# A change to a kernel

A Trainium2 kernel in Tile. Each change is traced through the code before it is run; then its result is given, and at the end why.

## The inputs

From the reference program:

~~~python
D_MODEL = 1024
BATCH = 1
SEQ = 512
DEPTH = 2
GRID_W = 64
CTX_LEN = 256
N_MIXERS = 2
N_HEADS = 16
HEAD_DIM = D_MODEL // N_HEADS
NA_KH = 8
NA_KW = 16
NA_QCB = NA_KW
NA_KCB = 2 * NA_KW
WA_KV_HEADS = 4
WA_GROUPS = N_HEADS // WA_KV_HEADS
WA_WINDOW = 128
WA_BLOCK = 128
D_FF = 2816
FFN_RES = 0.5
ROPE_BASE = 10000.0
N_MOD = 9
ALPHA = (2 * DEPTH) ** 0.25
BETA = (8 * DEPTH) ** -0.25
LN_EPS = 1e-5
NEG_INF = -1e30
N_NA_LAYERS = (DEPTH + 1) // 2
N_WA_LAYERS = DEPTH // 2
kernel_name = "hybrid_natten_swa_macaron_deepnorm"
_drawn_inputs = setup_inputs
def setup_inputs(seed: int = 0) -> dict:
    key = jax.random.key(seed)
    ks = jax.random.split(key, 16)
    f32 = jnp.float32
    dq = N_HEADS * HEAD_DIM
    dkv = WA_KV_HEADS * HEAD_DIM
    def nrm(k, shape, s):
        return jax.random.normal(k, shape, f32) * s
    return {
        "x": nrm(ks[0], (BATCH, SEQ, D_MODEL), 1.0),
        "c": nrm(ks[1], (BATCH, D_MODEL), 1.0),
        "ctx": nrm(ks[2], (BATCH, CTX_LEN, D_MODEL), 1.0),
        "c_ctx": nrm(ks[3], (D_MODEL,), 1.0),
        "w_mod": nrm(ks[4], (DEPTH, D_MODEL, N_MOD * D_MODEL), 0.5 * D_MODEL ** -0.5),
        "b_mod": nrm(ks[5], (DEPTH, N_MOD * D_MODEL), 0.02),
        "ln_g": 1.0 + nrm(ks[6], (DEPTH, 3, D_MODEL), 0.02),
        "ln_b": nrm(ks[7], (DEPTH, 3, D_MODEL), 0.02),
        "ffn_w_in": nrm(ks[8], (DEPTH, 2, D_MODEL, 2 * D_FF), D_MODEL ** -0.5),
        "ffn_w_out": nrm(ks[9], (DEPTH, 2, D_FF, D_MODEL), BETA * D_FF ** -0.5),
        "na_w_qkv": nrm(ks[10], (N_NA_LAYERS, D_MODEL, 3 * dq), D_MODEL ** -0.5),
        "na_w_o": nrm(ks[11], (N_NA_LAYERS, dq, D_MODEL), BETA * dq ** -0.5),
        "na_rpb": nrm(ks[12], (N_NA_LAYERS, N_HEADS, 2 * NA_KH - 1, 2 * NA_KW - 1), 0.1),
        "wa_w_qkv": nrm(ks[13], (N_WA_LAYERS, D_MODEL, dq + 2 * dkv), D_MODEL ** -0.5),
        "wa_w_o": nrm(ks[14], (N_WA_LAYERS, dq, D_MODEL), BETA * dq ** -0.5),
        "wa_sinks": nrm(ks[15], (N_WA_LAYERS, N_HEADS), 0.5),
    }
def setup_inputs(seed=0):
    import zlib
    import numpy as np
    out = dict(_drawn_inputs(seed))
    spreads = {}
    factors = {'ctx': 165.672, 'b_mod': 8.0, 'na_rpb': 58.878, 'wa_sinks': 178.929, 'c_ctx': 3.771}
    for name, (base, spread) in spreads.items():
        noise = np.random.default_rng([zlib.crc32(name.encode()), seed]).standard_normal(out[name].shape)
        drawn = base * np.exp(spread * noise) if base else spread * noise
        out[name] = __import__('jax').numpy.asarray(drawn.astype(out[name].dtype))
    for name, factor in factors.items():
        out[name] = (out[name] * factor).astype(out[name].dtype)
    return out
~~~

## The kernel

This version passes the check below. Parts that the changes do not touch are left out, as marked.

~~~python
import math
from contextlib import ExitStack
import concourse.bass as bass
import concourse.tile as tile
from concourse import mybir
from concourse._compat import with_exitstack
F32 = mybir.dt.float32
F32R = mybir.dt.float32r
BF16 = mybir.dt.bfloat16
I32 = mybir.dt.int32
AF = mybir.ActivationFunctionType
ALU = mybir.AluOpType
AX = mybir.AxisListType
PSUM = bass.MemoryType.PSUM
DRAM = bass.MemoryType.DRAM
P = 128
D = 1024
DT = D // P
NL = 512
NC = 256
NT = NL + NC
FF = 2816
NF = FF // P
NCH = NF // 2
EPS = 1e-5
ALPHA = 4.0 ** 0.25
BIG = 1e30
NH = 16
SLABS = 12
RING = 8
RAWS = 5
RW = 63
@with_exitstack
def hybrid_kernel(ctx: ExitStack, tc: tile.TileContext, h0, cc, crow, wmod, wmodt, bmod, lnp, wst,
                  rpbp, nmask, sinks, ropec, rmat, ident, wmask, out):
    nc = tc.nc
    cp = ctx.enter_context(tc.tile_pool(name="cp", bufs=1))
    rp = ctx.enter_context(tc.tile_pool(name="rp", bufs=1))
    wp = ctx.enter_context(tc.tile_pool(name="wp", bufs=1))
    tp = ctx.enter_context(tc.tile_pool(name="tp", bufs=1))
    pp = ctx.enter_context(tc.tile_pool(name="pp", bufs=1, space=PSUM))
    dp = ctx.enter_context(tc.tile_pool(name="dp", bufs=1, space=DRAM))
    banks = {"mm": 2, "s": 2, "c": 2, "t": 1, "o": 1}
    def bank(tag, nm):
        return pp.tile([P, 512], F32, tag=tag, name=nm, bufs=banks[tag])
    def t2(nm, tag="t2"):
        return tp.tile([P, 512], F32, tag=tag, name=nm, bufs={"t2": 6, "ln": 2, "sl": 2}[tag])
    c_sb = cp.tile([P, DT, 32], F32, name="c_sb")
    nc.sync.dma_start(c_sb[:], cc[:])
    idn = cp.tile([P, P], F32, name="idn")
    nc.scalar.dma_start(idn[:], ident[:])
    sel = cp.tile([P, 2], F32, name="sel")
    nc.vector.tensor_reduce(out=sel[:], in_=idn[:].rearrange("p (j s) -> p s j", j=4)[:, 0:2, :], axis=AX.X, op=ALU.add)
    bmod_sb = cp.tile([P, 2, 72], F32, name="bmod_sb")
    nc.scalar.dma_start(bmod_sb[:], bmod[:])
    lnp_sb = cp.tile([P, 2, 6, DT], F32, name="lnp_sb")
    nmask_sb = cp.tile([P, 3, 32], F32, name="nmask_sb")
    nsink = cp.tile([P, NH], F32, name="nsink")
    rm_sb = cp.tile([P, P], F32, name="rm_sb")
    onesd = cp.tile([P, P], F32, name="onesd")
    nc.vector.memset(onesd[:], 1.0 / D)
    zero = cp.tile([P, 4], F32, name="zero")
    nc.vector.memset(zero[:], 0.0)
    mod = [cp.tile([P, 72, 2], F32, name=f"mod{i}") for i in range(2)]
    nc.vector.memset(mod[1][:], 0.0)
    nc.scalar.activation(c_sb[:], c_sb[:], AF.Silu)
    z = [rp.tile([P, NT], F32, name=f"z{d}") for d in range(DT)]
    zl = [t[:, 0:NL] for t in z]
    zspare = rp.tile([P, NL], F32, name="zspare")
    uh = [rp.tile([P, NT], F32R, name=f"uh{d}") for d in range(DT)]
    ul = [rp.tile([P, NT], F32R, name=f"ul{d}") for d in range(DT)]
    def zt(d, c0, c1):
        return zl[d][:, c0:c1] if c1 <= NL else z[d][:, c0:c1]
    wpos, loaded = [0], [None]
    def flat_or_tiles(t, src):
        return t[:] if len(src.shape) == 2 else t[:].rearrange("p (k c) -> p k c", c=P)
    def raw_quarter(src, nm):
        raw = wp.tile([P, 512], F32, tag="wr", name=f"wr{nm}", bufs=RAWS)
        loaded[0] = nc.sync.dma_start(flat_or_tiles(raw, src), src)
        return raw
    def ring_pair(nm):
        return [wp.tile([P, 512], F32R, tag=f"w{x}", name=f"w{x}{nm}", bufs=RING) for x in "hl"]
    def split_w(hi, lo, src, mem=None, eng=nc.gpsimd, y=None):
        nc.scalar.copy(hi[:], src[:])
        if mem is None:
            x = eng.tensor_tensor(out=lo[:], in0=src[:], in1=hi[:].bitcast(F32), op=ALU.subtract)
            if eng is nc.vector:
                behind(x, y)
        else:
            nc.scalar.activation(lo[:], src[:], AF.Copy, scale=-1.0)
            nc.gpsimd.dma_start(flat_or_tiles(lo, mem), mem, accum_op=ALU.add)
    ph, phase_of = {}, [None, ExitStack()]
    def phase(x):
        if phase_of[0] != x:
            phase_of[1].close()
            ph.clear()
            phase_of[0] = x
            ph[x] = phase_of[1].enter_context(tc.tile_pool(name=f"ph{x}", bufs=1, reuse_waits="tile"))
    def wunit(slabs=False, again=None, adding=False):
        i = wpos[0] if again is None else again
        if again is None:
            wpos[0] += 1
        hs, ls = [], []
        for q in range(4):
            nm = f"{i}_{q}" + ("" if again is None else "b")
            mem = wst[i, :, q * 512:(q + 1) * 512]
            raw = raw_quarter(mem, nm)
            if slabs:
                hi, lo = [ph[slabs].tile([P, 512], F32R, tag="slab", name=f"w{x}{nm}", bufs={"S": SLABS, "L": 16}[slabs])
                          for x in "hl"]
            else:
                hi, lo = ring_pair(nm)
            split_w(hi, lo, raw, mem if adding else None)
            hs.append(hi)
            ls.append(lo)
        return hs, ls
    def kw(w, k, c0, c1):
        return [t[k // 2][:, k % 2 * 256 + c0:k % 2 * 256 + c1] for t in w]
    def rw(w, i, c0, c1):
        return [t[c0 // 256][:, i * 256 + c0 % 256:i * 256 + c0 % 256 + c1 - c0] for t in w]
    last_pe, agenda = [None], {}
    def at(point):
        for f in agenda.pop(point, ()):
            f()
    def mm3(ps, a, b, first, last):
        nc.tensor.matmul(ps, a[0], b[0], start=first, stop=False)
        nc.tensor.matmul(ps, a[0], b[1], start=False, stop=False)
        last_pe[0] = nc.tensor.matmul(ps, a[1], b[0], start=False, stop=last)
    def mmk(ps, w, m0, c0, c1, k0=0):
        for k in range(DT):
            kk = (k + k0) % DT
            mm3(ps, kw(w, kk, m0, m0 + P), [t[kk][:, c0:c1] for t in (uh, ul)], k == 0, k == DT - 1)
    def gemv(layer, ch, pieces, tag):
        nm = f"{layer}_{ch}"
        ps = bank(tag, f"gm{nm}")
        kt = 0
        for t in pieces:
            for j in range(t.shape[1]):
# ... lines 139 to 141 left out
                kt += 1
        ev = t2(f"gev{nm}")
        nc.scalar.copy(ev[:], ps[:])
        pt = bank(tag, f"gt{nm}")
        for j in range(4):
            nc.tensor.matmul(pt[:, 2 * j:2 * j + 2], ev[:, j * P:(j + 1) * P], sel[:], start=True, stop=True)
        for a in range(2):
            t = ch * 2 + 8 * a if ch < 4 else ch * 4 + 2 * a
            nc.vector.tensor_tensor(out=mod[layer][:, t:t + 2, :], in0=pt[:, 4 * a:4 * a + 4].rearrange("p (t s) -> p t s", s=2),
                                    in1=bmod_sb[:, layer, t:t + 2, None].broadcast_to([P, 2, 2]), op=ALU.add)
    bg, last, last_exp, wtq = [], [None], [None], [0]
    def gemv_dve(layer, *ranges):
        def products(t, half, cb, out, junk):
            wtq[0] += 1
            nm = f"wt{layer}_{t}_{half}"
            if phase_of[0] != "T":
                w = t2(nm)
            else:
                w = zspare if wtq[0] % 4 == 0 else t2(nm, "ln") if wtq[0] % 4 == 2 else \
                    ph["T"].tile([P, 512], F32, tag="wt", name=nm, bufs=2)
            nc.sync.dma_start(w[:], wmodt[layer, t, half])
            for st in sorted(out):
                x = nc.vector.tensor_tensor_reduce(out=junk[:], in0=w[:], in1=cb[st], scale=1.0, scalar=0.0,
                                                   op0=ALU.mult, op1=ALU.add, accum_out=out[st])
                behind(x, last[0])
                yield
        def rows_of_c(t0, half, streams):
            res = {}
            for st in streams:
                res[st] = t2(f"cr{layer}_{t0}_{half}_{st}")
                nc.sync.dma_start(res[st][:], crow[st, half:half + 1, :].broadcast_to([P, 512]))
            return res
        def steps():
            junk = t2(f"jk{layer}_{ranges[0][0]}", "ln")
            legs = [(r, half) for i, r in enumerate(ranges) for half in ((0, 1), (1, 0))[i % 2]]
            cb, now, ahead = {}, None, None
            for i, ((t0, t1, streams), half) in enumerate(legs):
                if i % 2 == 0:
                    acc = tp.tile([P, 48, 2, 2], F32, tag="gacc", name=f"ga{layer}_{t0}", bufs=1)[:, 0:t1 - t0]
                if half != now:
                    raws = ahead or rows_of_c(t0, half, streams)
                    now, cb, ahead = half, {}, None
                    for st in raws:
                        cb[st] = bank("ot"[st], f"cb{layer}_{t0}_{half}_{st}")[:]
                        behind(nc.scalar.activation(cb[st], raws[st][:], AF.Silu), last_exp[0])
                for t in range(t0, t1):
                    if t == t1 - 1 and i + 1 < len(legs) and legs[i + 1][1] != now:
                        ahead = rows_of_c(legs[i + 1][0][0], legs[i + 1][1], legs[i + 1][0][2])
                    yield from products(t, half, cb, {st: acc[:, t - t0, half, st:st + 1] for st in streams}, junk)
                if i % 2:
                    n = len(streams)
                    nc.vector.tensor_tensor(out=acc[:, :, 0, 0:n], in0=acc[:, :, 0, 0:n], in1=acc[:, :, 1, 0:n], op=ALU.add)
                    nc.vector.tensor_tensor(out=mod[layer][:, t0:t1, 0:n], in0=acc[:, :, 0, 0:n],
                                            in1=bmod_sb[:, layer, t0:t1, None].broadcast_to([P, t1 - t0, n]), op=ALU.add)
        bg.append((sum(2 * len(st) * (t1 - t0) for t0, t1, st in ranges), steps()))
    pace = [0.0, 0.0]
    def tick():
        pace[1] += pace[0]
        while bg and pace[1] >= 1:
            pace[1] -= 1
            if next(bg[0][1], "end") == "end":
                bg.pop(0)
    def mvec(layer, m):
        return mod[layer][:, m * 8:m * 8 + 8, :]
    def derive(layer, ln, mlayer, m, q=None):
        nm = f"{layer}_{ln}_{mlayer}_{m}_{q}"
        sl = slice(0, DT) if q is None else slice(q * 2, q * 2 + 2)
        n = sl.stop - sl.start
        sc = cp.tile([P, n, 2], F32, name=f"sc{nm}")
# ... lines 211 to 213 left out
        bi = cp.tile([P, n, 2], F32, name=f"bi{nm}")
# ... lines 215 to 219 left out
        ag = cp.tile([P, DT], F32, name=f"ag{nm}")
        ab = cp.tile([P, DT], F32, name=f"ab{nm}")
# ... lines 222 to 224 left out
    def gate(layer, m, w):
        gt = cp.tile([P, DT, 2], F32, name=f"gt{layer}_{m}")
        nc.vector.tensor_scalar(out=gt[:], in0=mvec(layer, m), scalar1=w, scalar2=None, op0=ALU.mult)
        return gt
    def rows(t):
        return t.rearrange("p (c r) -> p r c", r=8)
    def rowm(t):
        return t.rearrange("p (r c) -> p r c", c=64)
    def mod_out(nm, d, c0, c1, st, prm, rm=False, dd=None):
# ... lines 234 to 240 left out
        elif nm == "l0_1":
            uf = gp.tile([P, 256], F32, tag="gs", name=f"uf{nm}_{d}", bufs=6)
        elif n <= 256:
            uf = ph["S"].tile([P, 256], F32, tag="v", name=f"uf{nm}_{d}", bufs=9)
# ... lines 245 to 254 left out
        return hi, nc.vector.tensor_tensor(out=lo, in0=uv, in1=uo.bitcast(F32), op=ALU.subtract)
    def keep(d, c0, c1, prm, rm=False):
        zs = zt(d, c0, c1)
        if rm:
            room = zspare[:] if d == 0 else z[d - 1][:, 0:NL]
            nc.gpsimd.tensor_scalar(out=rowm(room), in0=rows(zs), scalar1=prm[2][:, d:d + 1], scalar2=prm[3][:, d:d + 1],
                                    op0=ALU.mult, op1=ALU.add)
            zl[d] = room
        elif prm[2] is None:
            nc.gpsimd.tensor_scalar(out=zs, in0=zs, scalar1=ALPHA, scalar2=0.0, op0=ALU.mult, op1=ALU.add)
        else:
            nc.gpsimd.tensor_scalar(out=zs, in0=zs, scalar1=prm[2][:, d:d + 1], scalar2=prm[3][:, d:d + 1],
                                    op0=ALU.mult, op1=ALU.add)
    def behind(x, y):
        if y is not None and x.ins.engine == y.ins.engine:
            tc.add_manual_dep(x.ins, y.ins.name, mybir.DependencyInfo(
                mybir.DependencyClass.NoSync, mybir.DependencyReason.DATA), reason="order")
    last_rstd, hold = [None], [None]
    def add(eng, out, a, b):
        behind(eng.tensor_tensor(out=out, in0=a, in1=b, op=ALU.add), hold[0])
    def rstd(nm, ve, n, room=None):
        y, t = [tp.tile([P, 4], F32, tag=x, name=f"{x}{nm}", bufs=2)[:, :n] for x in "yt"]
        t = t if room is None else room
        nc.vector.tensor_scalar(out=y.bitcast(I32), in0=ve.bitcast(I32), scalar1=-0.5, scalar2=float(0x5F3759DF),
                                op0=ALU.mult, op1=ALU.add)
        for _ in range(3):
            nc.vector.tensor_tensor(out=t, in0=ve, in1=y, op=ALU.mult)
            nc.vector.scalar_tensor_tensor(out=t, in0=t, scalar=-0.5, in1=y, op0=ALU.mult, op1=ALU.mult)
            last_rstd[0] = nc.vector.scalar_tensor_tensor(out=y, in0=t, scalar=1.5, in1=y, op0=ALU.add, op1=ALU.mult)
        return y
    def center(d, c0, c1, pm, made=None):
        zs = zt(d, c0, c1)
        x = nc.vector.tensor_tensor(out=zs, in0=zs, in1=pm, op=ALU.subtract)
        behind(x, hold[0])
        if made is not None:
            made.append(x)
        return zs
    def total(nm, n, src, split, part):
        accs = [t2(f"{nm}_{i}")[:, :n] for i in range(2)]
        a = src(0, accs[0])
# ... lines 295 to 304 left out
    def spread(nm, y, n, tag):
        pr = bank(tag, f"pr{nm}")
        for j in range(n // P):
            x = nc.tensor.matmul(pr[:, j * P:(j + 1) * P], y[:, j:j + 1].broadcast_to([P, P]), idn[:], start=True, stop=True)
            behind(x, last_pe[0])
        return pr[:, :n], x
    def layer_norm_pe(nm, c0, c1, tags, between):
        n = c1 - c0
        nj = n // P
        pm = bank(tags[0], f"pm{nm}")[:, :n]
        for d in range(DT):
            nc.tensor.matmul(pm, onesd[:], zt(d, c0, c1), start=d == 0, stop=d == DT - 1)
        pv, made = bank(tags[1], f"pv{nm}"), []
        nc.tensor.matmul(pv[:, :nj], idn[:], zero[:, :nj], start=True, stop=False)
        for d in range(DT):
            zs = center(d, c0, c1, pm, made)
            sq = t2(f"sq{nm}_{d}", "ln")[:, :n]
            nc.scalar.activation(sq, zs, AF.Square)
            for j in range(nj):
                nc.tensor.matmul(pv[:, j:j + 1], sq[:, j * P:(j + 1) * P], onesd[:, 0:1], start=False,
                                 stop=d == DT - 1 and j == nj - 1)
        between(made[-1])
        ve = tp.tile([P, 4], F32, tag="ve", name=f"ve{nm}", bufs=2)[:, :nj]
        nc.vector.tensor_scalar(out=ve, in0=pv[:, :nj], scalar1=EPS, scalar2=None, op0=ALU.add)
        pr, _ = spread(nm, rstd(nm, ve, nj), n, tags[2])
        def norm(d):
            return nc.vector.tensor_tensor(out=zt(d, c0, c1), in0=zt(d, c0, c1), in1=pr, op=ALU.mult)
        return norm
    prev_ln, kept = [None], []
    def layer_norm(nm, c0, c1, tag, pool=False):
        n = c1 - c0
        nj = n // P
        v = {}
        def sums():
            v["bk"] = bk = bank(tag, f"pm{nm}")
            v["part"] = bk[:, 256:256 + n] if n <= 256 else bank("t", f"pp{nm}")[:]
            v["acc"] = total(f"as{nm}", n, lambda d, acc: zt(d, c0, c1), 4, v["part"])
        def mean():
            v["pm"] = v["bk"][:, 0:n]
            behind(nc.tensor.matmul(v["pm"], onesd[:], v["acc"], start=True, stop=True), last_pe[0])
        def centers():
            zs = [center(d, c0, c1, v["pm"]) for d in range(DT)]
            def square(d, acc):
                sq = acc if acc is not None else t2(f"sq{nm}_{d}", "ln")[:, :n]
                nc.scalar.activation(sq, zs[d], AF.Square)
                return sq
            if not pool:
                v["acc"] = total(f"aq{nm}", n, square, 3, v["part"])
                return
            v["acc"] = acc = t2(f"aq{nm}")[:, :n]
            for d in range(DT):
                sq = t2(f"sq{nm}_{d}", "ln")[:, :n] if d else acc
                nc.gpsimd.tensor_tensor(out=sq, in0=zs[d], in1=zs[d], op=ALU.mult)
                if d:
                    nc.gpsimd.tensor_tensor(out=acc, in0=acc, in1=sq, op=ALU.add)
        def variance():
            pv = bank(tag, f"pv{nm}")
            for j in range(nj):
                x = nc.tensor.matmul(pv[:, j:j + 1], v["acc"][:, j * P:(j + 1) * P], onesd[:, 0:1], start=True, stop=True)
                behind(x, prev_ln[0])
                behind(x, last_pe[0])
            ve = pv[:, 8:8 + nj]
            nc.vector.tensor_scalar(out=ve, in0=pv[:, :nj], scalar1=EPS, scalar2=None, op0=ALU.add)
            v["y"] = rstd(nm, ve, nj, pv[:, 16:16 + nj])
        def spreading():
            v["pr"], prev_ln[0] = spread(nm, v["y"], n, tag)
        def norm(d):
            return nc.vector.tensor_tensor(out=zt(d, c0, c1), in0=zt(d, c0, c1), in1=v["pr"], op=ALU.mult)
        return [sums, mean, centers, variance, spreading], norm
    def mods(nm, norm, c0, c1, st, prm, rm):
        done = []
        for d in range(DT):
            x = norm(d)
            if d >= 2:
                behind(x, done[d - 2][0])
            if d >= 3:
                behind(x, done[d - 3][1])
            done.append(mod_out(nm, d, c0, c1, st, prm, rm))
    def accumulate(pd, d, c0, c1, st, gt):
        last[0] = nc.vector.scalar_tensor_tensor(out=zt(d, c0, c1), in0=pd, scalar=gt[:, d, st:st + 1], in1=zt(d, c0, c1),
                                       op0=ALU.mult, op1=ALU.add)
    def ffn(nm, groups, gt, mid, post, units=(), opened={}, head=None, apart=None):
        units = list(units)
        head = head or groups
        def unit(slabs=False):
            return units.pop(0) if units else wunit(slabs)
        def av(w, f, g, gh, gl, ps=None, k0=0):
            c0, c1, st = g
            n = c1 - c0
            if ps:
                pa, pv = ps
            else:
                pa = bank("mm", f"pa{nm}_{f}_{c0}")
                mmk(pa[:, :n], w, 0, c0, c1, k0)
                at(f"pa{nm}_{f}_{c0}")
                pv = bank("c", f"pv{nm}_{f}_{c0}")
                mmk(pv[:, :n], w, P, c0, c1, k0)
                at(f"pv{nm}_{f}_{c0}")
            sl = t2(f"sl{nm}_{f}_{c0}", "sl")
            nc.scalar.activation(sl[:, :n], pa[:, :n], AF.Silu)
            last[0] = nc.vector.tensor_tensor(out=pv[:, :n], in0=pv[:, :n], in1=sl[:, :n], op=ALU.mult)
            nc.scalar.copy(gh[:, c0:c1], pv[:, :n])
            evacuated[0] = nc.vector.tensor_tensor(out=gl[:, c0:c1], in0=pv[:, :n], in1=gh[:, c0:c1].bitcast(F32), op=ALU.subtract)
        turn = [0]
        def next_bank(nm):
            turn[0] += 1
            return bank(("mm", "s", "c")[turn[0] % 3], nm)
        def down(w, ci, gs, g, spread, tags="sst"):
            c0, c1, st = g
            for d in range(DT):
                pn = f"pd{nm}_{ci}_{c0}_{d}"
                pd = (next_bank(pn) if spread else bank(tags[d % 3], pn))[:, :c1 - c0]
                for i in range(2):
                    mm3(pd, rw(w, i, d * P, (d + 1) * P), [t[:, c0:c1] for t in gs[i]], i == 0, i == 1)
                accumulate(pd, d, c0, c1, st, gts[0])
                at(pn)
                if thin[0]:
                    tick()
        gts, thin = [], [False]
        nb = groups[-1][1] // 256
        n2 = nb * P
        def half(t, h):
            return t[:, 0:nb * 256].rearrange("p (a s b) -> p s a b", s=2, b=P)[:, h]
        def as_half(t):
            return t.rearrange("p (a b) -> p a b", b=P)
        ts = [[[None, None] for _ in range(4)] for _ in range(3)]
        paced, evacuated = nb == 3, [None]
        def op(eng, out, a, b, o):
            a, b = [half(y[0], y[1]).bitcast(F32) if isinstance(y, tuple) else as_half(y) for y in (a, b)]
            x = eng.tensor_tensor(out=as_half(out), in0=a, in1=b, op=o)
            if paced:
                behind(x, last[0])
        def save(saved):
            for j in range(4):
                for x, t in enumerate((uh, ul)):
                    nc.sync.dma_start(saved[x, j].rearrange("p (a b) -> p a b", b=P), half(t[j], 1).bitcast(F32))
        def sums(j):
            x1, x2 = [bank("s", f"x{nm}_{j}_{i}")[:, 0:n2] if paced else t2(f"x{nm}_{j}_{i}")[:, 0:n2] for i in range(2)]
            x3 = t2(f"x{nm}_{j}_2")[:, 0:n2]
            k = j + 4
            op(nc.vector, x1, (uh[j], 1), (uh[j], 0), ALU.subtract)
            op(nc.vector, x1, x1, (ul[j], 1), ALU.add)
            op(nc.vector, x1, x1, (ul[j], 0), ALU.subtract)
            op(nc.gpsimd, x3, (uh[k], 1), (uh[j], 1), ALU.subtract)
            op(nc.gpsimd, x3, x3, (ul[k], 1), ALU.add)
            op(nc.gpsimd, x3, x3, (ul[j], 1), ALU.subtract)
            op(nc.vector, x2, (uh[k], 1), x1, ALU.subtract)
            op(nc.vector, x2, x2, (ul[k], 1), ALU.add)
            for i, x in enumerate((x1, x2, x3)):
                hi, lo = [ph["T"].tile([P, 384], F32R, tag=f"T{i}{j}{y}", name=f"T{nm}_{i}_{j}{y}", bufs=1)[:, 0:n2] for y in "hl"]
                nc.scalar.copy(hi, x)
                y = nc.vector.tensor_tensor(out=lo, in0=x, in1=hi.bitcast(F32), op=ALU.subtract)
                if paced:
                    behind(y, last[0])
                ts[i][j] = [as_half(hi), as_half(lo)]
        def fourth():
            for j in range(4):
                x = t2(f"x{nm}_{j}_4")[:, 0:n2]
                k = j + 4
                for i, (a, b, o) in enumerate(((ts[1][j][0], half(uh[k], 0), ALU.subtract), (ts[1][j][1], half(ul[k], 0), ALU.subtract))):
                    y = x if i == 0 else t2(f"x{nm}_{j}_5")[:, 0:n2]
                    nc.gpsimd.tensor_tensor(out=as_half(y), in0=a.bitcast(F32), in1=b.bitcast(F32), op=o)
                behind(nc.vector.tensor_tensor(out=x, in0=x, in1=y, op=ALU.add), evacuated[0])
                nc.scalar.copy(half(uh[j], 1), as_half(x))
                nc.vector.tensor_tensor(out=half(ul[j], 1), in0=as_half(x), in1=half(uh[j], 1).bitcast(F32), op=ALU.subtract)
        def restore(saved):
            for j in range(4):
                for x, t in enumerate((uh, ul)):
                    nc.sync.dma_start(half(t[j], 1).bitcast(F32), saved[x, j].rearrange("p (a b) -> p a b", b=P))
        def quarters(u):
# ... lines 475 to 477 left out
            def tt(n, a, b, o):
                t = t2(f"S{u}_{n}")
                nc.gpsimd.tensor_tensor(out=t[:], in0=a[:], in1=b[:], op=o)
                return t
            def pair(n, src):
                hi, lo = ring_pair(f"{u}_{n}")
                split_w(hi, lo, src, eng=nc.vector if nb == 2 and n in ("a11", "a12", "a22", "s3") else nc.gpsimd,
                        y=evacuated[0])
                return hi, lo
# ... lines 487 to 493 left out
        def seven(un, u, gh, gl):
# ... lines 495 to 497 left out
            def product(n, b):
                ps = next_bank(f"p{n}{un}")
                for k in range(4):
                    mm3(as_half(ps[:, 0:n2]), [t[:, k * P:(k + 1) * P] for t in w[n]], b[k], k == 0, k == 3)
                return ps[:, 0:n2]
            def op(out, x, y, o=ALU.add):
                last[0] = nc.vector.tensor_tensor(out=out, in0=x, in1=y, op=o)
            def finish(v, x, h):
                op(v, v, x, ALU.mult)
                nc.scalar.copy(half(gh, h), as_half(v))
                op(half(gl, h), as_half(v), half(gh, h).bitcast(F32), ALU.subtract)
            sa, sb = [t2(f"y{un}_{i}", "sl")[:, 0:n2] for i in range(2)]
            va, vb = [ph["T"].tile([P, 384], F32, tag=f"y{i}", name=f"y{i}{un}", bufs=2 - i)[:, 0:n2] for i in range(2)]
# ... lines 511 to 516 left out
            tick()
            if mid is not None:
                bias_rows(1)
            op(vb, product(3, ts[0]), va)
# ... lines 521 to 529 left out
            x = product(6, x4)
            op(x, va, x, ALU.subtract)
            finish(x, sa, 0)
            tick()
        if mid is not None:
            mid()
        gts.append(gt())
        late_downs, js, saved = [], [], None
        s0 = 2
        weight = [1.2 if bg and opened else 0, 0] + [1.0] * (NCH - 1 - s0) + [1.5]
        each = sum(n + 1 for n, _ in bg) / (sum(weight) - 0.1)
        def g_tiles(ci, pool=None):
            pool, tag, n = (ph["L"], "lg", 4) if pool else (gp, "gs", 6)
            return [[pool.tile([P, NT], F32R, tag=tag, name=f"g{x}{nm}_{ci}_{i}", bufs=n) for x in "hl"] for i in range(2)]
        a, b = groups
        for ci in range(s0):
            if ci == 0 and apart:
                phase("S")
            if ci:
                phase("T")
                pace[0] = each * weight[ci] / 4
            if ci == s0 - 1:
                saved = dp.tile([2, 4, P, n2], F32, name=f"sv{nm}")
                save(saved)
                js = list(range(4))
                for _ in range(1 if paced else 4):
                    sums(js.pop(0))
            thin[0] = ci == 0 and weight[0] > 0
            if thin[0]:
                pace[0] = each * weight[0] / 20
            w = [unit("S" if i == 2 and ci == 0 and apart else False) for i in range(3)]
            gs = g_tiles(ci)
            def avs(*todo):
                for g, i in todo:
                    av(w[i], f"{ci}_{i}", g, *gs[i], opened.get((i, g)) if ci == 0 else None)
                    if thin[0] or ci:
                        tick()
                    if ci == s0 - 1 and js:
                        sums(js.pop(0))
            def dn(g):
                down(w[2], f"{ci}", gs, g, thin[0] or ci > 0, "sss" if apart else "sst")
            if ci == 0 and apart:
                for g in head:
                    avs((g, 0), (g, 1))
                    dn(g)
            else:
                avs(*([(g, i) for g in head for i in range(2)] if ci == 0 else [(a, 0), (b, 0), (a, 1), (b, 1)]))
                dn(a)
                dn(b)
            thin[0] = False
            if ci == s0 - 1:
                fourth()
            if mid is not None and ci == 1:
                bias_tables()
        for ci in range(s0, NCH - 1):
            pace[0] = each * weight[ci] / 14
            gs = g_tiles(ci)
            def lagging(ci=ci, gs=gs, u=wpos[0] + 2):
                w = wunit(again=u, adding=True)
                for g in ([(0, NL, 0)] if nb == 2 else groups):
                    down(w, f"{ci}", gs, g, True)
            for i in range(2):
                seven(f"{nm}_{ci}_{i}", wpos[0] + i, *gs[i])
                if mid is not None:
                    bias_rows(1)
                while i == 0 and late_downs:
                    late_downs.pop()()
            late_downs.append(lagging)
            wpos[0] += 3
# ... lines 599 to 601 left out
        wpos[0] += 3
        gl = g_tiles("l", True)
        thin[0] = bool(bg)
        pace[0] = each * weight[-1] / 10
        ws = [wunit(again=u)]
        av(ws[0], "l_0", a, *gl[0], None, 4)
        tick()
        wd = [wunit("L", again=u - 1)]
        down(wd[0], f"{NCH - 2}", gs, a, True)
        ws.append(wunit(again=u + 1))
        av(ws[1], "l_1", a, *gl[1], None, 4)
        tick()
        if thin[0]:
            pace[0] = 1
            while bg:
                tick()
        thin[0] = False
        wd.append(wunit("L", again=u + 2))
        down(wd[1], "l", gl, a, True)
        for i in range(2):
            av(ws[i], f"l_{i}", b, *gl[i], None, 4)
        post(0)
        down(wd[0], f"{NCH - 2}", gs, b, False, "sss")
        down(wd[1], "l", gl, b, False, "sss")
        post(1)
    def wo_pairs(nm, w, os, groups, gt, tags, base=0):
        for c0, c1, st in groups:
            for d in range(DT):
                pd = bank(tags[d % len(tags)], f"po{nm}_{c0}_{d}")[:, :c1 - c0]
                for i in range(2):
                    mm3(pd, rw(w, i, d * P, (d + 1) * P), [t[:, c0 - base:c1 - base] for t in os[i]], i == 0, i == 1)
                accumulate(pd, d, c0, c1, st, gt)
                at(f"po{nm}_{c0}_{d}")
    evq, trq = [0], [0]
    def evac(out, in_):
        evq[0] += 1
        if evq[0] % 2:
            nc.scalar.copy(out, in_)
        else:
            nc.vector.tensor_copy(out, in_)
    def slab(nm):
        return ph["S"].tile([P, NT], F32R, tag="slab", name=nm, bufs=SLABS)
    LOW, HIGH = slice(0, 64), slice(64, 128)
    def stack_q(q0, q1, c0, c1, src, scale):
        for q, hi, lo in ((q0, LOW, HIGH), (q1, HIGH, LOW)):
            nc.scalar.activation(q[hi, c0:c1], src[hi, :], AF.Copy, scale=scale)
            nc.vector.scalar_tensor_tensor(out=q[lo, c0:c1], in0=src[hi, :], scalar=scale, in1=q[hi, c0:c1].bitcast(F32),
                                           op0=ALU.mult, op1=ALU.subtract)
    def stack_k(k0, k1, kl0, kl1, c0, c1, src):
        for k, kl, own, other in ((k0, kl0, LOW, HIGH), (k1, kl1, HIGH, LOW)):
            nc.scalar.copy(k[own, c0:c1], src[own, :])
            nc.scalar.copy(k[other, c0:c1], src[own, :])
            nc.vector.tensor_tensor(out=kl[own, c0:c1], in0=src[own, :], in1=k[own, c0:c1].bitcast(F32), op=ALU.subtract)
            nc.scalar.copy(kl[other, c0:c1], kl[own, c0:c1].bitcast(F32))
    def scores(ps, q, k, kl, qc, kc):
        nc.tensor.matmul(ps, q[:, qc], k[:, kc], start=True, stop=False)
        nc.tensor.matmul(ps, q[:, qc], kl[:, kc], start=False, stop=True)
    def v_tiles(nm, w, js=range(NT // P), tags=("mm",)):
        res = []
        for j in js:
            ps = bank(tags[j % len(tags)], f"v{nm}_{j}")
            for k in range(DT):
                mm3(ps[:, :256], [t[k][:, j * P:(j + 1) * P] for t in (uh, ul)], kw(w, k, 0, 256), k == 0, k == DT - 1)
            at(f"v{nm}_{j}")
            vt = vtile(f"vt{nm}_{j}")
            evac(vt[:], ps[:, :256])
            res.append(vt)
        return res
    def vtile(nm):
        return ph["S"].tile([P, 256], F32, tag="v", name=nm, bufs=9)
    def transpose(nm, p, order, tags):
        trq[0] += 1
        pt = bank(tags[trq[0] % len(tags)], f"tp{nm}")
        for j, s in enumerate(order):
            nc.tensor.transpose(pt[:, j * P:(j + 1) * P], p[:, s * P:(s + 1) * P], idn[:])
        n = len(order) * P
        evac(p[:, :n], pt[:, :n])
        return p
    def pv_mm(po, terms):
        for i, t in enumerate(terms):
            for h in range(2):
                last_pe[0] = nc.tensor.matmul(po[64 * h:64 * h + 64, :], t[h][0], t[h][1], start=i == 0, stop=i == len(terms) - 1)
    def split_o(oh, ol, po):
        nc.scalar.copy(oh, po)
        nc.vector.tensor_tensor(out=ol, in0=po, in1=oh.bitcast(F32), op=ALU.subtract)
    def scale_p(p, r):
        nc.gpsimd.tensor_scalar(out=p, in0=p, scalar1=r, scalar2=0.0, op0=ALU.mult, op1=ALU.add)
    def small(tag, nm):
        return tp.tile([P, 2], F32, tag=tag, name=nm, bufs=4)
    xd = dp.tile([NH, 8, RW, 8], F32, name="xd")
    yd = dp.tile([NH, 8, 16, RW * 8], F32, name="yd")
    def constants():
        for t, src in ((lnp_sb, lnp), (nmask_sb, nmask), (rm_sb, rmat)):
            behind(nc.sync.dma_start(t[:], src[:]), loaded[0])
        nc.sync.dma_start(nsink[:], sinks[:].broadcast_to([P, NH]))
        nc.vector.tensor_scalar(out=nsink[:], in0=nsink[:], scalar1=-1.0, scalar2=None, op0=ALU.mult)
    def bias_tables():
        for r in range(8):
            behind(nc.sync.dma_start(xd[:, r], rpbp[:, :, 7 - r:15 - r]), loaded[0])
    heads = list(range(NH))
    def bias_rows(n):
        for _ in range(min(n, len(heads))):
            h = heads.pop(0)
            behind(nc.sync.dma_start(yd[h], xd[h].rearrange("r c e -> r (c e)")[:, None, :].broadcast_to([8, 16, RW * 8])),
                   loaded[0])
    KS = [0, 64, 192, 256]
    def na_mixer(gt):
# ... lines 709 to 713 left out
            def half(pr, c0, c1, again=None):
                if ws[pr] is None or again is not None:
                    ws[pr] = wunit(again=again)
                sl = qk[pr]
                tag = "c" if qd == 0 and pr else "mm"
                ps = bank(tag, f"pq{qd}_{pr}_{c0}")[:, :c1 - c0]
                mmk(ps, ws[pr], 0, c0, c1)
                at(f"pq{qd}_{pr}_{c0}")
                stack_q(*sl[0:2], c0, c1, ps, -0.125)
                ps = bank(tag, f"pk{qd}_{pr}_{c0}")[:, :c1 - c0]
                mmk(ps, ws[pr], P, c0, c1)
                at(f"pk{qd}_{pr}_{c0}")
                stack_k(*sl[2:6], c0, c1, ps)
# ... lines 727 to 730 left out
                vt = v_tiles(f"n{qd}", wv, range(4), ("mm", "c"))
                half(0, NL, NT, i0)
                half(1, NL, NT, i0 + 1)
                vt += v_tiles(f"n{qd}", wv, range(4, 6), ("mm", "c"))
# ... lines 735 to 746 left out
        def vcols(t, pr, h):
            return t[:, pr * 128 + h * 64:pr * 128 + h * 64 + 64]
        def lat(qd, pr, st, oh, ol, cbs=range(4)):
# ... lines 750 to 752 left out
            for h in range(2):
                hh = qd * 4 + pr * 2 + h
                nb = gp.tile([P, 3, 256], F32, tag="gs", name=f"nb{hh}_{cbs[0]}", bufs=6)
# ... lines 756 to 814 left out
        def o_tiles(qd):
            return [[gp.tile([P, NT], F32R, tag="gs", name=f"o{x}{qd}_{pr}", bufs=6) for x in "hl"] for pr in range(2)]
# ... lines 817 to 829 left out
        def wo2(i):
            wo_pairs(f"n2_{i}", w2, os, g3[i:i + 1], gt, ("c", "mm") if i == 0 else ("c",))
        def wo3(i):
            wo_pairs(f"n3_{i}", w3, room[i], g3[i:i + 1], gt, ("c", "mm") if i == 0 else ("c", "s"), g3[i][0])
        def lat3(i, pr):
            lat(3, pr, st, *room[i][pr], range(2 * i, 2 * i + 2))
        def c3(pr):
            cself(3, pr, st, *room[2][pr])
# ... lines 838 to 849 left out
    mkb = cp.tile([P, 2, P], BF16, name="mkb")
    idb = cp.tile([P, P], BF16, name="idb")
    nc.vector.tensor_copy(idb[:], idn[:])
    def wa_mixer(gt):
        phase("S")
        rc = []
        for i in range(2):
            t = gp.tile([P, NL], F32, tag="gs", name=f"rc{i}", bufs=6)
# ... lines 858 to 862 left out
        def rope(nm, ps, scale):
            qe = t2(f"qe{nm}")
            nc.scalar.activation(qe[:], ps[:], AF.Copy, scale=scale)
            pr = bank("mm", f"pr{nm}")
            nc.tensor.matmul(pr[:], rm_sb[:], qe[:], start=True, stop=True)
            sn = t2(f"sn{nm}")
            nc.vector.tensor_tensor(out=sn[:], in0=pr[:], in1=rc[1][:], op=ALU.mult)
            nc.gpsimd.tensor_tensor(out=qe[:], in0=qe[:], in1=rc[0][:], op=ALU.mult)
            nc.vector.tensor_tensor(out=sn[:], in0=qe[:], in1=sn[:], op=ALU.add)
            return sn
# ... lines 873 to 881 left out
        def proj(u):
            w = wunit()
            qs = []
            for i in range(2):
                ps = bank("mm", f"wq{u}_{i}")
                mmk(ps[:], w, i * P, 0, NL)
                at(f"wq{u}_{i}")
                sl = [slab(f"wq{u}_{i}_{x}") for x in range(2)]
                stack_q(*sl, 0, NL, rope(f"q{u}_{i}", ps, -0.125), 1.0)
                qs.append(sl)
            return qs
# ... lines 893 to 897 left out
        vt += v_tiles("w", wunit(again=iv), range(4, 6), ("mm", "c"))
        def attn(s, q, oh, ol, bs=range(4), tags=("t", "mm")):
            kp = s // 4
            k = ks[kp]
            hd = kp * 8 + s % 4
            po = bank("o", f"wo{s}_{bs[0]}")
            def sink(h):
                return nsink[:, hd + 4 * h:hd + 4 * h + 1]
# ... lines 906 to 963 left out
                def vcols(t, h):
                    return t[:, (kp * 2 + h) * 64:(kp * 2 + h + 1) * 64]
# ... lines 966 to 971 left out
        def o_tiles(u):
            return [[gp.tile([P, NT], F32R, tag="gs", name=f"wo{x}{u}_{i}", bufs=6) for x in "hl"] for i in range(2)]
# ... lines 974 to 981 left out
        for gi, g in enumerate(((0, 256, 0), (256, 512, 0))):
# ... lines 983 to 989 left out
    first, opened = [], []
    def open_av():
        for f in range(2):
            opened.append([(bank("mm", f"pa0a_{f}"), bank("c", f"pv0a_{f}"))] +
                          [(bank("s", "pa0a_b"), bank("s", "pv0a_b"))] * (f == 0))
    def step_av(q, f):
        for (c0, c1, _), ps in zip(g2, opened[f]):
            for i in range(2):
                for k in (2 * q, 2 * q + 1):
                    mm3(ps[i][:, :c1 - c0], kw(first[f], k, i * P, i * P + P), [t[k][:, c0:c1] for t in (uh, ul)],
                        k == 0, k == DT - 1)
    with tc.tile_pool(name="pre", bufs=1) as fp:
        open_av()
        for q in range(4):
            pieces = []
            for i in range(2):
                t = fp.tile([P, 4, 512], F32, tag="wm", name=f"wm0_{q}_{i}", bufs=7)
# ... lines 1007 to 1026 left out
    gp = ctx.enter_context(tc.tile_pool(name="gp", bufs=1))
    ctx.callback(lambda: phase_of[1].close())
    cur = {}
    def ln(key, gi, g, layer, l, mlayer, m, tag, rm=False, held=True, pool=False):
        c0, c1, st = g
        nm = f"{key}_{gi}"
        parts, norm = layer_norm(nm, c0, c1, tag, pool)
        rm = rm and c1 <= NL
        def part(p):
            hold[0] = last_rstd[0] if held else None
            p()
        def out():
            if key not in cur:
                cur[key] = derive(layer, l, mlayer, m)
            mods(nm, norm, c0, c1, st, cur[key], rm)
        def kept():
            for d in range(DT):
                keep(d, c0, c1, cur[key], rm)
        return [lambda p=p: part(p) for p in parts] + [out, kept]
    def plan(**points):
        for p, fs in points.items():
            agenda.setdefault(p, []).extend(fs)
    fin = []
    def final(gi):
        c0, c1, st = g1[gi]
        def write(gi, norm, x=None):
            c0, c1, st = g1[gi]
            for d in range(DT):
                behind(norm(d), x)
                ot = t2(f"ot{gi}_{d}", "ln" if d < 3 else "t2")[:, :c1 - c0]
                s1, s2 = lnp_sb[:, 0, 5, d:d + 1], lnp_sb[:, 1, 5, d:d + 1]
                if gi and d % 2:
                    nc.gpsimd.tensor_scalar(out=ot, in0=zt(d, c0, c1), scalar1=s1, scalar2=s2, op0=ALU.mult, op1=ALU.add)
                else:
                    nc.scalar.activation(ot, zt(d, c0, c1), AF.Identity, scale=s1, bias=s2)
                nc.sync.dma_start(out[:, d, c0:c1], ot)
        if gi:
            write(1, layer_norm_pe("fin_1", c0, c1, ("mm", "s", "mm"), lambda x: write(0, fin[0], x)))
        else:
            parts, norm = layer_norm("fin_0", c0, c1, "o")
            for p in parts:
                hold[0] = last_rstd[0]
                p()
            fin.append(norm)
    def late_gate():
        gemv_dve(0, (16, 24, (0, 1)), (40, 72, (0, 1)), (24, 40, (0, 1)))
        for _ in range(33):
            next(bg[0][1])
        bg[0] = (bg[0][0] - 33, bg[0][1])
        constants()
    def whole(x, head):
        return lambda gi: [f() for f in (x[:6] if gi == 0 else head)]
    l0 = [ln("l0", i, g, 0, 0, 0, 3, "o") for i, g in enumerate(g2)]
    l1 = [ln("l1", i, g, 0, 1, 0, 6, ("mm", "t", "o")[i], held=False, pool=i == 0) for i, g in enumerate(g3)]
    l2 = [ln("l2", i, g, 0, 2, 1, 0, "o") for i, g in enumerate(g2)]
    l3 = [ln("l3", i, g, 1, 0, 1, 3, "o", True) for i, g in enumerate(g2)]
    l4 = [ln("l4", i, g, 1, 1, 1, 6, ("mm", "o")[i], pool=i == 0) for i, g in enumerate(g1)]
    ffn("0a", g2, lambda: gate(0, 2, 0.5), late_gate, whole(l0[0], l0[1][:1]), first,
        {(f, g): ps for f in range(2) for g, ps in zip(g2, opened[f])})
    plan(pq0_0_0=l0[1][1:3], pk0_1_0=l0[1][3:4], vn0_1=l0[1][4:6] + l0[0][6:] + l0[1][6:])
    plan(pon3_0_0_7=l1[0][:1], o3_0_2=l1[0][1:2], o3_0_3=l1[0][2:3], pon2_1_256_7=l1[0][3:4], pon2_2_512_7=l1[0][4:5],
         o3_1_3=l1[0][5:], pon3_2_512_7=l1[2][:1], pon3_1_256_5=l1[2][1:3], pon3_1_256_7=l1[1][:1])
    na_mixer(gate(0, 5, 1.0))
    gemv_dve(1, (0, 24, (0, 1)))
    plan(pv0b_0_0_0=l1[1][1:2], pa0b_0_1_0=l1[1][2:3], pv0b_0_1_0=l1[2][3:4], pd0b_0_0_4=l1[2][4:], pd0b_0_0_7=l1[1][3:4],
         pa0b_0_0_512=l1[1][4:])
    ffn("0b", g2, lambda: gate(0, 8, 0.5), None, whole(l2[0], l2[1][:1]), head=[g3[0], g3[2], g3[1]], apart=True)
    gemv_dve(1, (24, 40, (0, 1)), (40, 72, (0,)))
    plan(pa1a_0_0_0=l2[0][6:], pa1a_0_1_0=l2[1][1:3], pd1a_0_0_1=l2[1][3:4], pd1a_0_0_4=l2[1][4:])
    ffn("1a", g2, lambda: gate(1, 2, 0.5), None, whole(l3[0], l3[1][:1]), apart=True)
    plan(vw_3=l3[1][1:3], wk1=l3[1][3:4], wq0_0=l3[1][4:6] + l3[0][6:] + l3[1][6:])
    plan(wo6_2=l4[0][:1], wo6_3=l4[0][1:2], wo7_2=l4[0][2:3], pow3_1_256_2=l4[0][3:4], pow3_1_256_6=l4[0][4:6],
         pow3_1_256_7=l4[1][:1])
    wa_mixer(gate(1, 5, 1.0))
    plan(pa1b_0_0_0=l4[0][6:], pv1b_0_0_0=l4[1][1:3], pd1b_0_0_3=l4[1][3:4], pd1b_0_0_7=l4[1][4:])
    ffn("1b", g1, lambda: gate(1, 8, 0.5), None, final, apart=True)
    assert not agenda, list(agenda)
def _tokens(a):
    return a.T.reshape(DT, P, -1).transpose(1, 0, 2)
def _k_unit(w):
    return w.reshape(DT, P, 256).transpose(1, 0, 2).reshape(P, 2048)
def _r_unit(w):
    return w.reshape(2, P, 4, 256).transpose(1, 2, 0, 3).reshape(P, 2048)
# ... lines 1110 to 1127 left out
    def ffn_units(i, j):
        for ci in range(NCH):
            for q in (2 * ci, 2 * ci + 1):
                units.append(_k_unit(np.concatenate([ffn_w_in[i, j][:, q * P:(q + 1) * P],
                                                     ffn_w_in[i, j][:, FF + q * P:FF + (q + 1) * P]], 1)))
            units.append(_r_unit(ffn_w_out[i, j][2 * ci * P:2 * (ci + 1) * P]))
# ... lines 1134 to 1190 left out
_NAMES = ["h0", "cc", "crow", "wmod", "wmodt", "bmod", "lnp", "wst", "rpbp", "nmask", "sinks", "ropec", "rmat", "ident", "wmask"]
def kernel(**inputs):
# ... lines 1193 to 1200 left out
    for name in _NAMES:
        a = _np.ascontiguousarray(lay[name])
        arrays[f"in_{name}_dram"] = a
        args.append(nc.dram_tensor(f"in_{name}_dram", a.shape, _mybir.dt.from_np(a.dtype), kind="ExternalInput").ap())
    args.append(nc.dram_tensor("out_0_dram", (P, DT, NL), F32, kind="ExternalOutput").ap())
# ... lines 1206 to 1210 left out
~~~

## The check

Each version is built for the chip and then run in the instruction-level simulator with its race detector on. The run must end, and the outputs must be finite and agree with the reference within bounds. A version can fail by a data race, a semaphore race, a deadlock, NaN or inf, wrong values, a read of memory that it has not written, or a refusal by the build. The simulator fills memory that was never written with NaN and refuses most reads of bytes that still belong to an earlier tile. Tile gives a tile its slot at its first write; tiles of one tag take their slots in the order in which the code first writes them, while other ready work may be reordered; a deadlock over slots is found when the kernel is built.

## Change 1, to the kernel above

~~~diff
--- before.py
+++ after.py
@@ -119,6 +119,9 @@
     def rw(w, i, c0, c1):
         return [t[c0 // 256][:, i * 256 + c0 % 256:i * 256 + c0 % 256 + c1 - c0] for t in w]
     last_pe, agenda = [None], {}
+    def plan(more=(), **points):
+        for p, fs in list(points.items()) + list(dict(more).items()):
+            agenda.setdefault(p, []).extend(fs)
     def at(point):
         for f in agenda.pop(point, ()):
             f()
@@ -438,18 +441,20 @@
             for j in range(4):
                 for x, t in enumerate((uh, ul)):
                     nc.sync.dma_start(saved[x, j].rearrange("p (a b) -> p a b", b=P), half(t[j], 1).bitcast(F32))
-        def sums(j):
-            x1, x2 = [bank("s", f"x{nm}_{j}_{i}")[:, 0:n2] if paced else t2(f"x{nm}_{j}_{i}")[:, 0:n2] for i in range(2)]
+        def sums(j, pool=False):
+            x1, x2 = [bank("s", f"x{nm}_{j}_{i}")[:, 0:n2] if paced and not pool else t2(f"x{nm}_{j}_{i}")[:, 0:n2]
+                      for i in range(2)]
+            eng = nc.gpsimd if pool else nc.vector
             x3 = t2(f"x{nm}_{j}_2")[:, 0:n2]
             k = j + 4
-            op(nc.vector, x1, (uh[j], 1), (uh[j], 0), ALU.subtract)
-            op(nc.vector, x1, x1, (ul[j], 1), ALU.add)
-            op(nc.vector, x1, x1, (ul[j], 0), ALU.subtract)
+            op(eng, x1, (uh[j], 1), (uh[j], 0), ALU.subtract)
+            op(eng, x1, x1, (ul[j], 1), ALU.add)
+            op(eng, x1, x1, (ul[j], 0), ALU.subtract)
             op(nc.gpsimd, x3, (uh[k], 1), (uh[j], 1), ALU.subtract)
             op(nc.gpsimd, x3, x3, (ul[k], 1), ALU.add)
             op(nc.gpsimd, x3, x3, (ul[j], 1), ALU.subtract)
-            op(nc.vector, x2, (uh[k], 1), x1, ALU.subtract)
-            op(nc.vector, x2, x2, (ul[k], 1), ALU.add)
+            op(eng, x2, (uh[k], 1), x1, ALU.subtract)
+            op(eng, x2, x2, (ul[k], 1), ALU.add)
             for i, x in enumerate((x1, x2, x3)):
                 hi, lo = [ph["T"].tile([P, 384], F32R, tag=f"T{i}{j}{y}", name=f"T{nm}_{i}_{j}{y}", bufs=1)[:, 0:n2] for y in "hl"]
                 nc.scalar.copy(hi, x)
@@ -536,12 +541,13 @@
         gts.append(gt())
         late_downs, js, saved = [], [], None
         s0 = 2
-        weight = [1.2 if bg and opened else 0, 0] + [1.0] * (NCH - 1 - s0) + [1.5]
+        weight = [0, 0] + [1.0] * (NCH - 1 - s0) + [1.5]
         each = sum(n + 1 for n, _ in bg) / (sum(weight) - 0.1)
         def g_tiles(ci, pool=None):
             pool, tag, n = (ph["L"], "lg", 4) if pool else (gp, "gs", 6)
             return [[pool.tile([P, NT], F32R, tag=tag, name=f"g{x}{nm}_{ci}_{i}", bufs=n) for x in "hl"] for i in range(2)]
         a, b = groups
+        first_downs = []
         for ci in range(s0):
             if ci == 0 and apart:
                 phase("S")
@@ -552,31 +558,34 @@
                 saved = dp.tile([2, 4, P, n2], F32, name=f"sv{nm}")
                 save(saved)
                 js = list(range(4))
-                for _ in range(1 if paced else 4):
-                    sums(js.pop(0))
-            thin[0] = ci == 0 and weight[0] > 0
-            if thin[0]:
-                pace[0] = each * weight[0] / 20
+                for _ in range(2 if opened else 1 if paced else 4):
+                    sums(js.pop(0), bool(opened))
             w = [unit("S" if i == 2 and ci == 0 and apart else False) for i in range(3)]
             gs = g_tiles(ci)
             def avs(*todo):
                 for g, i in todo:
                     av(w[i], f"{ci}_{i}", g, *gs[i], opened.get((i, g)) if ci == 0 else None)
-                    if thin[0] or ci:
+                    if ci:
                         tick()
                     if ci == s0 - 1 and js:
                         sums(js.pop(0))
-            def dn(g):
-                down(w[2], f"{ci}", gs, g, thin[0] or ci > 0, "sss" if apart else "sst")
+            def dn(g, ci=ci, w=w, gs=gs):
+                down(w[2], f"{ci}", gs, g, ci > 0, "sss" if apart else "sst")
             if ci == 0 and apart:
                 for g in head:
                     avs((g, 0), (g, 1))
                     dn(g)
+            elif ci == 0:
+                avs(*[(g, i) for g in head for i in range(2)])
+                first_downs.append(dn)
             else:
-                avs(*([(g, i) for g in head for i in range(2)] if ci == 0 else [(a, 0), (b, 0), (a, 1), (b, 1)]))
+                avs((a, 0), (b, 0))
+                for f in first_downs:
+                    f(a)
+                    f(b)
+                avs((a, 1), (b, 1))
                 dn(a)
                 dn(b)
-            thin[0] = False
             if ci == s0 - 1:
                 fourth()
             if mid is not None and ci == 1:
@@ -618,12 +627,16 @@
         thin[0] = False
         wd.append(wunit("L", again=u + 2))
         down(wd[1], "l", gl, a, True)
-        for i in range(2):
-            av(ws[i], f"l_{i}", b, *gl[i], None, 4)
-        post(0)
-        down(wd[0], f"{NCH - 2}", gs, b, False, "sss")
+        parts = post(0)
+        av(ws[0], "l_0", b, *gl[0], None, 4)
+        for f in parts[:3]:
+            f()
+        av(ws[1], "l_1", b, *gl[1], None, 4)
+        plan({f"pd{nm}_{NCH - 2}_{b[0]}_7": parts[3:4], f"pd{nm}_l_{b[0]}_4": parts[4:]})
+        down(wd[0], f"{NCH - 2}", gs, b, False, "sst")
         down(wd[1], "l", gl, b, False, "sss")
-        post(1)
+        for f in post(1):
+            f()
     def wo_pairs(nm, w, os, groups, gt, tags, base=0):
         for c0, c1, st in groups:
             for d in range(DT):
@@ -1043,9 +1056,6 @@
             for d in range(DT):
                 keep(d, c0, c1, cur[key], rm)
         return [lambda p=p: part(p) for p in parts] + [out, kept]
-    def plan(**points):
-        for p, fs in points.items():
-            agenda.setdefault(p, []).extend(fs)
     fin = []
     def final(gi):
         c0, c1, st = g1[gi]
@@ -1061,13 +1071,13 @@
                     nc.scalar.activation(ot, zt(d, c0, c1), AF.Identity, scale=s1, bias=s2)
                 nc.sync.dma_start(out[:, d, c0:c1], ot)
         if gi:
-            write(1, layer_norm_pe("fin_1", c0, c1, ("mm", "s", "mm"), lambda x: write(0, fin[0], x)))
-        else:
-            parts, norm = layer_norm("fin_0", c0, c1, "o")
-            for p in parts:
-                hold[0] = last_rstd[0]
-                p()
-            fin.append(norm)
+            return [lambda: write(1, layer_norm_pe("fin_1", c0, c1, ("mm", "s", "mm"), lambda x: write(0, fin[0], x)))]
+        parts, norm = layer_norm("fin_0", c0, c1, "o")
+        fin.append(norm)
+        def part(p):
+            hold[0] = last_rstd[0]
+            p()
+        return [lambda p=p: part(p) for p in parts]
     def late_gate():
         gemv_dve(0, (16, 24, (0, 1)), (40, 72, (0, 1)), (24, 40, (0, 1)))
         for _ in range(33):
@@ -1075,7 +1085,7 @@
         bg[0] = (bg[0][0] - 33, bg[0][1])
         constants()
     def whole(x, head):
-        return lambda gi: [f() for f in (x[:6] if gi == 0 else head)]
+        return lambda gi: x[:6] if gi == 0 else head
     l0 = [ln("l0", i, g, 0, 0, 0, 3, "o") for i, g in enumerate(g2)]
     l1 = [ln("l1", i, g, 0, 1, 0, 6, ("mm", "t", "o")[i], held=False, pool=i == 0) for i, g in enumerate(g3)]
     l2 = [ln("l2", i, g, 0, 2, 1, 0, "o") for i, g in enumerate(g2)]
~~~

### Trace

1. Hunks in order.
 - `plan` moves up beside `agenda` and gains a positional `more`.
 - `sums(j, pool)`: with `pool`, x1 and x2 come from tag "t2" rather than bank "s", and their arithmetic runs on gpsimd.
 - `weight[0]` becomes 0 always; the pacing for ci 0 goes; two pooled `sums` run ahead when `opened`.
 - `avs` ticks only for ci > 0. `dn` binds ci, w, gs as defaults and passes `ci > 0` as `spread`.
 - For the non-apart ffn, the downs of ci 0 are deferred into ci 1, between its first and second pair of avs.
 - The tail: `post(0)` returns parts, which are called or planned; the first down of group b uses "sst".
 - The old `plan` goes; `final` and `whole` return lists.

2. `plan`. `dict(())` is empty, so keyword calls add the same points as before. The new call passes a dict keyed `pd{nm}_{NCH - 2}_{b[0]}_7` and `pd{nm}_l_{b[0]}_4`. `down` builds `pd{nm}_{ci}_{c0}_{d}` with ci `f"{NCH - 2}"` or "l" and c0 = b[0], then calls `at(pn)`, so both keys are met after the plan call. The final assert on agenda stays satisfied.

3. Pooled `sums`. Does gpsimd get a PSUM operand? With `pool` the condition `paced and not pool` is false, so x1 and x2 are SBUF tiles; uh and ul are SBUF too. The later `sums(js.pop(0))` call leaves pool False and uses nc.vector with bank "s". The Trainium skill bars GpSimd from PSUM, and no such access arises. In `op`, `behind` compares engines, so it adds no edge for a gpsimd instruction behind a vector `last[0]`. Each call takes three "t2" tiles of the six; their last readers are the hi/lo splits just below. This closes.

4. Deferred downs: which arguments reach `down`? Only "0a" lacks `apart`, and its groups are g2. `dn` at ci 0 binds ci=0, its own w and its own gs, so the later rebinding of w and gs does no harm. `spread` is `0 > 0`, False, and tags are "sst". So d = 0..7 take s, s, t, s, s, t, s, s. In the version before, `thin[0]` was true for 0a (`bg and opened` gave 1.2), so spread was true and `next_bank` used only mm, s, c. Bank "t" is therefore a new claim at this place. Who else holds it?

5. Holder of "t". `mid()` is `late_gate`, called before the loop over ci. It queues `gemv_dve(0, (16, 24, (0, 1)), (40, 72, (0, 1)), (24, 40, (0, 1)))` and runs 33 `next`.
 - Legs: range 16–24 halves 0, 1; range 40–72 halves 1, 0; range 24–40 halves 0, 1.
 - Leg 0: 8 t times 2 streams = 16 yields on half 0. At the 17th `next`, half changes and `cb[st] = bank("ot"[st], ...)` puts stream 1 of half 1 into "t", written by the Silu activation.
 - Leg 1: 16 yields, total 32. The 33rd `next` does the mod sums and enters leg 2 with half 1, equal to `now`, so cb is kept; it emits the product t=40, stream 0.
 - Leg 2 holds 32 × 2 = 64 products on half 1, of which 63 remain, 32 of them reading cb[1]. So bank "t" (one buffer) is live when the loop starts, and its last reader is t=71.

6. Can those 63 products be emitted before the deferred down? `pace` starts `[0.0, 0.0]` and 0a is the first ffn. At ci 0 `avs` no longer ticks, and `thin[0]` is False when dn runs. At ci 1 `pace[0] = each * weight[ci] / 4` with weight[1] = 0, so `tick()` adds 0 and `pace[1] >= 1` never holds. No product is emitted before `f(a)`. The next that can be emitted come from ticks inside `seven` at ci 2.

7. Does the tile `pd0a_0_0_2` merely wait, with the readers slipping ahead by reordering? Each product is tied with `behind(x, last[0])`, and `last[0]` by then is a DVE instruction of ci 1's last down or of later work. The question becomes whether that one needs pd0a_0_0_2.
 - g tiles: tag "gs" has 6 slots; ci 0 takes 4, read by the deferred down. ci 1's av (a,0) and (b,0) fill the other 2.
 - av (a,1) writes `gh[:, c0:c1]`, the first write of the seventh gs tile. It needs a ci 0 g tile back, but every ci 0 g tile is read by the matmuls of d=2 (`gs[i]` for i = 0, 1), which wait for "t".
 - So the copy of av (a,1) into gh waits while its `pv` holds one "c" bank, and av (b,1) likewise holds the second "c".
 - ci 1's `dn(a)` needs gs[1], so it cannot run. Its `next_bank` tiles include "c", which come ahead of the "c" tiles of `seven`, as tiles of one tag are first written in code order.
 - The products in `seven` rotate through mm, s and c, so they stand behind those.
 Lines 511 to 516 of `seven` are left out, so which op precedes its first tick is not printed. This does not rescue the case: all 32 stream 1 products must be emitted over many ticks, each behind the then-current `last[0]`. `seven` also calls `finish`, which writes new gs tiles that are blocked too.

8. The cycle therefore reads: pd0a_0_0_2 waits for slot "t"; the slot waits for the release of cb[1]; the release waits for products through t=71; those stand behind DVE work of the later chunks; that work waits for gs tiles and "c" banks held up by the deferred downs, including pd0a_0_0_2. No engine choice opens it, since the second buffer does not exist: `"t": 1`.

9. Remaining places. Before the tail, `while bg: tick()` under `thin[0]` drains the products, so "t" is free of cb when the "sst" down of group b runs; other users of "t" there are the `pp` tile of l0's sums, consumed in program order before it. `post(0)` for l0 returns six parts: sums, mean and centers are called, variance is planned at the `_7` point, spreading and out at `_4`. For `final` there are five parts, and `fin.append(norm)` comes before `write(0, fin[0], x)`. `post(1)` returns a list in both forms. The apart ffns call `dn` straight away with "sss". Nothing further fails here.

10. Forecast: steps 4 to 8 give a slot cycle on bank "t" that arises while the kernel is built, before any data could differ. It holds on every schedule, because ordering edges and slot order, not timing, carry it. Deadlock is expected first.

Verdict before the run: it deadlocks (chance of passing: 4 in 100).

### Result

The version deadlocked.

~~~text
DeadlockException: Deadlock detected!
Tile wt0_46_1_1656 (needed by I-1657, InstDMACopy from kernel.py::165) is waiting for a slot of tag 'wt' of pool 'phT' (bufs=2); all of that tag's slots are held by wt0_42_1_1498, wt0_44_1_1553.
Tile wt0_45_1_1574 (needed by I-1575, InstDMACopy from kernel.py::165) is waiting for a slot of tag 'ln' of pool 'tp' (bufs=2); all of that tag's slots are held by jk0_16_513, wt0_41_1_1480.
Tile pd0a_0_0_2_1012 (needed by I-1013, InstMatmult from kernel.py::129) is waiting for a slot of tag 't' of pool 'pp' (bufs=1); all of that tag's slots are held by cb0_16_1_1_561.
Tile gh0a_1_1_838 (needed by I-1177, InstTensorCopy from kernel.py::409) is waiting for a slot of tag 'gs' of pool 'gp' (bufs=6); all of that tag's slots are held by gh0a_0_0_632, gh0a_0_1_634, gh0a_1_0_836, gl0a_0_0_633, gl0a_0_1_635, gl0a_1_0_837.
Tile wr7_01_1580 (needed by I-1581, InstDMACopy from kernel.py::79) is waiting for a slot of tag 'wr' of pool 'wp' (bufs=5); all of that tag's slots are held by wr6_00_1402, wr6_01_1404, wr6_10_1406, wr6_11_1408, wr7_00_1578.
Tile pd0a_1_0_1_1242 (needed by I-1243, InstMatmult from kernel.py::129) is waiting for a slot of tag 'c' of pool 'pp' (bufs=2); all of that tag's slots are held by pv0a_1_1_0_1149, pv0a_1_1_512_1204.
Tile pd0a_1_0_6_1282 (needed by I-1283, InstMatmult from kernel.py::129) is waiting for a slot of tag 's' of pool 'pp' (bufs=2); all of that tag's slots are held by pd0a_1_0_0_1234, pd0a_1_0_3_1258.
Tile pd0a_1_512_0_1298 (needed by I-1299, InstMatmult from kernel.py::129) is waiting for a slot of tag 'mm' of pool 'pp' (bufs=2); all of that tag's slots are held by pd0a_1_0_2_1250, pd0a_1_0_5_1274.
Tile x0a_2_5_1378 (needed by I-1379, InstTensorTensor from kernel.py::471) is waiting for a slot of tag 't2' of pool 'tp' (bufs=6); all of that tag's slots are held by wt0_40_1_598, x0a_0_4_1362, x0a_0_5_1364, x0a_1_4_1369, x0a_1_5_1371, x0a_2_4_1376.
[cut]
~~~

## Trying a fix

Steps 4 to 8 found this: `pd0a_0_0_2` waits for tag 't' behind `cb0_16_1_1`, while `gh0a_1_1` waits for 'gs' behind the four ci 0 tiles. The repair keeps deferred downs off "t"; the rotation through mm, s and c does so. The message is cut.

~~~diff
--- before.py
+++ after.py
@@ -571,5 +571,5 @@
                         sums(js.pop(0))
             def dn(g, ci=ci, w=w, gs=gs):
-                down(w[2], f"{ci}", gs, g, ci > 0, "sss" if apart else "sst")
+                down(w[2], f"{ci}", gs, g, ci > 0 or not apart, "sss")
             if ci == 0 and apart:
                 for g in head:
~~~

The deferred downs of 0a take the banks mm, s and c, which the preceding avs and sums release without any background product. The four gs tiles then come back and the av (a, 1) can write its own. The tail's "sst" stays, since the products have drained there. What remains is `wt0_40_1`, which keeps one of six "t2" slots until the first tick of `seven`, and weight rings held longer. The left-out lines of `quarters` bound that only likely. Chance of passing: 79 in 100.

The patched version passed the check.

The run confirms that the deferred downs of chunk 0 build and pass on the rotation through "mm", "s" and "c"; the patched version was not run on a chip. The patch cures the fault for the check. It gives up the `"sst"` tags, and so bank "t", for these downs; the deferral and the tail's `"sst"` stay. No run tested a hunk alone, so none is proven by itself.

## Why change 1 failed

The rule, from the code and the message, is that a tile that finds all of its tag's slots held waits until the last use of one of their holders has finished, so a tile must not be left with only slots whose last use is ordered behind work that needs that tile. Before the change, `thin[0]` made the downs of chunk 0 in 0a spread, so `next_bank` kept them off "t", and their ticks let background products out between them.

On a chip. The build stops while the instructions are being ordered, so no program exists and nothing reaches a chip.

The trace in hindsight. The forecast was right. Steps 4 to 6 decided it: the `"sst"` tags, the holder of "t", and the zero pace. Recounted: 16 + 16 + 1 steps, 63 products left on half 1 of range 40 to 72, 32 of them stream 1. One phrase of step 7 is too strong: chunk 1's `dn(a)` did start, since `pd0a_1_0_0`, `pd0a_1_0_2`, `pd0a_1_0_3` and `pd0a_1_0_5` hold banks in the message; without gs[1] it could not end, so the cycle stands. Step 7 notes that the start of `seven` is left out; the stuck `wt0_46_1` shows that the products do stop short of t=71. The trace named no second fault, and the patched version passed with the tail's `"sst"` in place, as step 9 expects.

To carry over. When a change defers work or alters its bank tags in this kernel, list what will still hold the slots of each tag that the work takes, in PSUM or SBUF, with one buffer or more. Then check that a slot it needs can come free without a last reader that is ordered behind that same work.
